# A change to a kernel

A Trainium2 kernel in Tile. Each change is traced through the code before it is run; then its result is given, and at the end why.

## The inputs

From the reference program:

~~~python
D_MODEL = 1024
BATCH = 1
SEQ = 512
DEPTH = 1
CHUNK = 64
EPS = 1e-6
D_A = D_MODEL
CONV_A = 3
D_B = D_MODEL
LRU_HEADS = 16
LRU_BW = D_B // LRU_HEADS
CONV_B = 4
LRU_C = 8.0
D_C = D_MODEL
RWKV_HEAD = 64
RWKV_HEADS = D_C // RWKV_HEAD
R_W = 64
R_A = 64
R_V = 32
R_G = 128
LNX_EPS = RWKV_HEAD * 1e-5
D_FF = 4 * D_MODEL
N_BRANCH = 3
COLS_A = 3 * D_A
COLS_B = 2 * D_B
COLS_GATE = N_BRANCH * D_MODEL
COLS_C = 3 * D_C + R_W + R_A + R_G
N_IN = COLS_A + COLS_B + COLS_GATE + COLS_C
DEPTH_2 = 2
GRID_W = 64
Q_BLOCK = 128
ROPE_THETA = 10000.0
MLA_HEADS = 8
MLA_Q_LORA = 512
MLA_KV_LORA = 256
MLA_NOPE = 64
MLA_ROPE = 32
MLA_V = 64
GQA_Q_HEADS = 8
GQA_KV_HEADS = 2
GQA_HEAD_DIM = 64
DIFF_HEADS = 8
DIFF_QK = 64
DIFF_V = 2 * DIFF_QK
REL_BUCKETS = 32
REL_MAX_DIST = 128
MOE_GROUPS = 4
MOE_EXPERTS_PER_GROUP = 8
MOE_EXPERTS = MOE_GROUPS * MOE_EXPERTS_PER_GROUP
MOE_TOP_K = 2
MOE_HIDDEN = 512
MOE_BLOCK = 128
AB_IN = sum(AB_SPLITS)
C_OUT = DIFF_HEADS * DIFF_V
def setup_inputs(seed=0):
    out = dict(first_inputs(seed))
    for name, value in second_inputs(seed + 1).items():
        if name != "x":
            out[name + "_2"] = value
    return out
def setup_inputs(seed=0):
    import zlib
    import numpy as np
    out = dict(_drawn_inputs(seed))
    spreads = {}
    factors = {'merge_b': 8.0,
     'lru_conv_b': 5.93,
     'lru_ba': 8.0,
     'lru_bi': 8.0,
     'rwkv_w2': 8.0,
     'rwkv_a0': 3.889,
     'rwkv_a2': 3.914,
     'rwkv_kk': 3.74,
     'rwkv_ka': 3.554,
     'rwkv_lnx_g': 3.142,
     'rwkv_lnx_b': 8.0,
     'norm_mix_2': 8.0,
     'norm_ffn_2': 4.076,
     'ab_q_a_norm_2': 8.0,
     'ab_w_qb_2': 3.135,
     'ab_kv_a_norm_2': 8.0,
     'ab_mla_qn_2': 8.0,
     'ab_mla_kn_2': 8.0,
     'ab_gqa_qn_2': 8.0,
     'ab_gqa_kn_2': 8.0,
     'c_qn_2': 8.0,
     'c_kn_2': 8.0,
     'c_lam_q1_2': 6.641,
     'c_lam_k1_2': 3.791,
     'c_lam_q2_2': 5.016,
     'c_lam_k2_2': 200.0,
     'c_subln_2': 8.0,
     'moe_b_group_2': 5.707,
     'moe_b_expert_2': 7.805}
    for name, (base, spread) in spreads.items():
        noise = np.random.default_rng([zlib.crc32(name.encode()), seed]).standard_normal(out[name].shape)
        drawn = base * np.exp(spread * noise) if base else spread * noise
        out[name] = __import__('jax').numpy.asarray(drawn.astype(out[name].dtype))
    for name, factor in factors.items():
        out[name] = (out[name] * factor).astype(out[name].dtype)
    return out
~~~

## The kernel

This version passes the check below. Parts that the changes do not touch are left out, as marked.

~~~python
import math
from contextlib import ExitStack
import numpy as np
import concourse.bass as bass
import concourse.tile as tile
from concourse import mybir
F32 = mybir.dt.float32
F32R = mybir.dt.float32r
I32 = mybir.dt.int32
AF = mybir.ActivationFunctionType
ALU = mybir.AluOpType
AX = mybir.AxisListType
PSUM = bass.MemoryType.PSUM
DRAM = bass.MemoryType.DRAM
P = 128
T = 512
# ... lines 17 to 22 stand in the diff
_VECS = ["norm1_g", "merge_ba", "merge_bb", "merge_bc", "ca0", "ca1", "ca2", "cb0", "cb1", "cb2", "cb3",
         "lru_conv_b", "lru_ba", "lru_bi", "lru_a_param", "mu_r", "mu_k", "mu_v", "rwkv_w0", "rwkv_a0",
         "rwkv_kk", "rwkv_ka", "rwkv_rk", "rwkv_lnx_g", "rwkv_lnx_b", "norm2_g"]
VI = {n: i for i, n in enumerate(_VECS)}
def _chan(v):
# ... lines 28 to 34 left out
def lay_out_first(i):
    g = lambda n: np.asarray(i[n])
    vec = {n: g(n)[0] for n in ["norm1_g", "lru_conv_b", "lru_ba", "lru_bi", "lru_a_param", "rwkv_w0", "rwkv_a0",
                                "rwkv_kk", "rwkv_ka", "rwkv_lnx_g", "rwkv_lnx_b", "norm2_g"]}
# ... lines 39 to 51 left out
    for j in range(NJ):
        for o in (base, base + D, base + 2 * D, D, 2 * D, 0, 3 * D, 4 * D, 5 * D, 6 * D, 7 * D):
            order.append(np.arange(o + j * P, o + (j + 1) * P))
    win = np.stack([np.ascontiguousarray(w_in[:, o]).reshape(NJ, P, P).transpose(1, 0, 2).reshape(P, D) for o in order])
    bd = []
    for n in ("lru_wa", "lru_wi"):
# ... lines 58 to 62 left out
        bd.append(b)
    return dict(
        x=np.ascontiguousarray(g("x")[0]), pv=pv, mul=mul, win=win,
        lru_w=np.ascontiguousarray(np.stack(bd, axis=1)),
        w2a2=np.ascontiguousarray(np.concatenate([g("rwkv_w2")[0], g("rwkv_a2")[0]], axis=0)),
# ... lines 68 to 73 left out
def shape_constants():
# ... lines 75 to 78 left out
    s, t = np.meshgrid(np.arange(L), np.arange(L), indexing="ij")
    m = np.concatenate([(s < t), (s <= t)], axis=1).astype(np.float32)
    mask = np.tile(m, (4, 1))
    reset = np.zeros((P, NCH, L + 1), np.float32)
# ... lines 83 to 86 left out
def split3(nc, hi, lo, full, eng_lo=None):
    nc.scalar.activation(hi, full, AF.Copy)
    (eng_lo or nc.vector).tensor_tensor(lo, full, hi.bitcast(F32), op=ALU.subtract)
# ... lines 90 to 93 left out
def row_squares(nc, K, ss, x, b, half, eng=None, junk=None):
    if eng is not None:
# ... lines 96 to 98 left out
    nc.scalar.activation(K.junk, x[:, b, half * T:(half + 1) * T], AF.Square, accum_out=ss[:, b, half:half + 1])
def inv_rms(nc, K, ss, b, n=D, eps=1e-6, scale=None):
    v = K.small.tile([P, 1], F32, tag="nv", name="nv", bufs=4)
    nc.vector.tensor_tensor(v, ss[:, b, 0:1], ss[:, b, 1:2], op=ALU.add)
    if scale is not None:
        nc.vector.tensor_scalar(v, v, scale, scale, op0=ALU.mult, op1=ALU.mult)
    nc.vector.tensor_scalar(v, v, 1.0 / n, eps, op0=ALU.mult, op1=ALU.add)
    r = K.small.tile([P, 1], F32, tag="nr", name="nr", bufs=8)
    nc.gpsimd.tensor_tensor(r, v, K.mhalf, op=ALU.pow)
    return r
def sums(K, name):
    return K.small.tile([P, 4, 2], F32, tag="ss" + name, name="ss" + name)
def weights(nc, K, src):
    raw = K.wp.tile([P, D], F32, tag="raw", name="raw", bufs=3)
    nc.sync.dma_start(raw, src)
# ... lines 114 to 122 left out
def channels(nc, K, ps, xn, gain, shift=None):
    for k in range(NJ):
        pt = to_channels(nc, K, ps, xn, k)
        if shift is None:
            nc.scalar.activation(K.hh[:, k], pt, AF.Copy, scale=gain(k))
            nc.vector.scalar_tensor_tensor(K.hl[:, k], pt, gain(k), K.hh[:, k].bitcast(F32), op0=ALU.mult, op1=ALU.subtract)
        else:
            nc.scalar.activation(K.hh[:, k], pt, AF.Identity, scale=gain(k), bias=shift(k))
            t = K.tmp.tile([P, T], F32, tag="lo", name="lo")
            nc.vector.scalar_tensor_tensor(t, pt, gain(k), K.hh[:, k].bitcast(F32), op0=ALU.mult, op1=ALU.subtract)
            nc.gpsimd.tensor_scalar(K.hl[:, k], t, 1.0, shift(k), op0=ALU.mult, op1=ALU.add)
def first_block(tc, K, d, stage=9, dbg=None):
# ... lines 135 to 138 left out
    pool2 = lambda name, bufs=1, **k: es2.enter_context(tc.tile_pool(name=name, bufs=bufs, **k))
    cst = pool2("cst1")
    ps = pool2("ps1", 3, space=PSUM)
    psx = pool2("psx1", 2, space=PSUM)
    psc = pool2("psc1", 1, space=PSUM)
    drp = pool2("drp", 2, space=DRAM)
    def load(shape, src, name, pl=cst, eng=nc.sync):
        t = pl.tile(shape, F32, name=name)
        eng.dma_start(t, src)
# ... lines 148 to 150 left out
    V = lambda n, j: pv[:, VI[n] * NJ + j: VI[n] * NJ + j + 1]
# ... lines 152 to 154 left out
    mask = load([P, 2 * L], d["mask"], "mask", eng=nc.scalar)
    reset = load([P, NCH * (L + 1)], d["reset"], "reset", eng=nc.scalar)
# ... lines 157 to 169 left out
    tp = pool2("tp", 2)
    der = {}
    def derive(name, *a, src, **k):
        t = cst.tile([P, NJ], F32, name="d_" + name)
        nc.vector.tensor_scalar(t, VV(src), *a, **k)
# ... lines 175 to 180 stand in the diff
    oml = cst.tile([P, 2], F32, name="oml")
    nc.vector.tensor_scalar(oml, mul, -1.0, 1.0, op0=ALU.mult, op1=ALU.add)
    sp = cst.tile([P, NJ], F32, name="sp")
    s_e = cst.tile([P, NJ], F32, name="s_e")
    s_y = cst.tile([P, NJ], F32, name="s_y")
# ... lines 186 to 204 left out
    nc.vector.memset(ecn, -EC / 16)
    ecp = cst.tile([P, 1], F32, name="ecp")
    nc.vector.memset(ecp, EC / 16)
    blk2 = cst.tile([P, 2], F32, name="blk2")
    nc.gpsimd.tensor_copy(blk2, blk[:, 0:P:64])
    blk2m = cst.tile([P, 2], F32, name="blk2m")
    nc.vector.tensor_scalar(blk2m, blk2, 1.0 / 64, None, op0=ALU.mult)
    cen = cst.tile([P, P], F32, name="cen")
    nc.vector.scalar_tensor_tensor(cen, blk, -1.0 / 64, ident, op0=ALU.mult, op1=ALU.add)
    def dense(idx, name):
        wh, wl = weights(nc, K, d["win"][idx])
        wh, wl = (t.rearrange("p (k f) -> p k f", f=P) for t in (wh, wl))
        o = ps.tile([P, T], F32, tag="mm", name="d_" + name)
        for k in range(NJ):
            mm3(nc, o, wh[:, k], wl[:, k], hh[:, k], hl[:, k], k == 0, k == NJ - 1)
        return o
    def shift(out, src, mu, om):
        nc.scalar.activation(out, src, AF.Copy, scale=om)
        nc.vector.scalar_tensor_tensor(out[:, 1:], src[:, :T - 1], mu, out[:, 1:], op0=ALU.mult, op1=ALU.add)
    xwa = cst.tile([P, T], F32, name="xwa")
    o = dense(0, "xwa")
    shift(xwa, o, mul[:, 0:1], oml[:, 0:1])
    nc.scalar.activation(xwa[:64], xwa[:64], AF.Tanh)
    xg = cst.tile([P, T], F32, name="xg")
    o = dense(1, "xg")
    shift(xg, o, mul[:, 1:2], oml[:, 1:2])
    nc.scalar.activation(xg, xg, AF.Tanh, scale=0.5)
    nc.vector.tensor_scalar(xg, xg, 0.5, 0.5, op0=ALU.mult, op1=ALU.add)
    NB = 2
    vz = [cst.tile([P, NCH, NB, 64], F32, name=f"vz{i}") for i in range(2)]
    psr = psc.tile([P, 2, NB, 64], F32, name="psr")
    nc.vector.memset(psr, 0.0)
    mt = {}
    m_t = {}
    def wtile(name, n=T):
        return tp.tile([P, n], F32, tag="t", name=name, bufs=K.nt)
    def wpart(src, name):
# ... lines 242 to 312 stand in the diff
        nc.vector.tensor_tensor(bv, bo, vs, op=ALU.mult)
        MT = rk.tile([P, NCH, 2 * L], F32, tag="MT", name="MT")
        BK = rk.tile([P, NCH, 64], F32, tag="BK", name="BK")
        for hb in range(2):
            pm = psx.tile([P, 8, 2 * L], F32, tag="x", name="pm")
            for c8 in range(8):
                c = hb * 8 + c8
                for h in range(2):
                    q = slice(64 * h, 64 * h + 64)
                    nc.tensor.matmul(pm[q, c8], bk[q, c].rearrange("p a l -> p (a l)"),
                                     ar[q, c].rearrange("p a l -> p (a l)"), start=True, stop=True,
                                     tile_position=(64 * h, 64 * h))
            nc.vector.tensor_tensor(MT[:, hb * 8:hb * 8 + 8], pm, mask.unsqueeze(1).to_broadcast([P, 8, 2 * L]), op=ALU.mult)
# ... lines 326 to 331 stand in the diff
                c = hb * 8 + c8
                for h in range(2):
                    q = slice(64 * h, 64 * h + 64)
# ... lines 335 to 340 stand in the diff
                c = hb * 8 + c8
                for h in range(2):
                    q = slice(64 * h, 64 * h + 64)
                    o = slice(64 * h + 32, 64 * h + 64)
                    nc.tensor.matmul(pb[o, c8], vs[q, c * L:(c + 1) * L], cen[q, q], start=True, stop=True,
                                     tile_position=(64 * h, 64 * h + 32))
# ... lines 347 to 352 stand in the diff
            for h in range(2):
                q = slice(64 * h, 64 * h + 64)
# ... lines 355 to 360 stand in the diff
                c = hb * 8 + c8
                for h in range(2):
                    o = slice(64 * h, 64 * h + 32)
                    o2 = slice(64 * h + 32, 64 * h + 64)
                    nc.tensor.matmul(pb[o, c8], MT[o2, c, 0:L], st["vz"][o2, c, jj], start=True, stop=True,
                                     tile_position=(64 * h + 32, 64 * h))
            for h in range(2):
                o = slice(64 * h, 64 * h + 32)
                nc.scalar.activation(st["vz"][o, hb * 8:hb * 8 + 8, jj], pb[o], AF.Copy)
        st["AM"].append(AM)
        st["ar"].append(ar)
        st["MT"].append(MT)
        st["BK"].append(BK)
        st["bv"].append(bv)
    def solve(st):
        n = NB * 2 * NCH
        at = tp.tile([n, L, L], F32, tag="at", name="at", bufs=1)
        xt = tp.tile([n, L, L], F32, tag="xt", name="xt", bufs=1)
        tm = tp.tile([n, L * L // 4 + 16], F32, tag="tm", name="tm", bufs=1)
        nc.sync.dma_start(at, st["ad"].rearrange("j h c s t -> (j h c) s t"))
        nc.gpsimd.memset(xt, 0.0)
        nc.gpsimd.memset(xt.rearrange("p s t -> p (s t)")[:, 0:L * L:L + 1], 1.0)
        for t in range(L - 1, 0, -1):
            w = L - t
            m = tm[:, :t * w].rearrange("p (s c) -> p s c", c=w)
            nc.vector.tensor_tensor(m, at[:, 0:t, t:t + 1].to_broadcast([n, t, w]),
                                    xt[:, t:t + 1, t:].to_broadcast([n, t, w]), op=ALU.mult)
            nc.vector.tensor_tensor(xt[:, 0:t, t:], xt[:, 0:t, t:], m, op=ALU.add)
        nc.sync.dma_start(st["td"].rearrange("j h c s t -> (j h c) s t"), xt)
        for jj in range(NB):
            TT = rk.tile([P, NCH, L], F32, tag="TT", name="TT", bufs=2)
            for h in range(2):
                for i in range(2):
                    nc.sync.dma_start(TT[64 * h + L * i:64 * h + L * i + L], st["td"][jj, h].rearrange("c s t -> s c t"))
# ... lines 395 to 400 stand in the diff
            for c in range(NCH):
                for h in range(2):
                    q = slice(64 * h, 64 * h + 64)
                    o = slice(64 * h + 32 * (c % 2), 64 * h + 32 * (c % 2) + 32)
# ... lines 405 to 410 stand in the diff
                    c = hb * 8 + c8
                    for h in range(2):
                        o = slice(64 * h, 64 * h + 32)
                        nc.tensor.matmul(pt[o, c8], TT[o, c], st["vz"][o, c, jj], start=True, stop=True, tile_position=(64 * h, 64 * h))
                for h in range(2):
                    o = slice(64 * h, 64 * h + 32)
                    nc.scalar.activation(st["vz"][o, hb * 8:hb * 8 + 8, jj], pt[o], AF.Copy)
    def chain(st):
        Vz = st["vz"]
        u0 = None
        ys = [psx.tile([P, T], F32, tag="y", name="y") for _ in range(NB)]
        heads = [(jj, h, slice(64 * h, 64 * h + 64)) for jj in range(NB) for h in range(2)]
        for c in range(NCH):
            uv = Vz[:, c]
            if c:
                for jj, h, q in heads:
                    nc.tensor.matmul(psr[64 * h:64 * h + 32, 0, jj], st["MT"][jj][q, c, 0:L], u0[q, jj], start=True, stop=True,
                                     tile_position=(64 * h, 64 * h))
                uv = tp.tile([P, NB, 64], F32, tag="uv", name="uv")
                nc.vector.tensor_tensor(uv, psr[:, 0], Vz[:, c], op=ALU.add)
            if c < NCH - 1:
                for jj, h, q in heads:
                    nc.tensor.matmul(psr[q, 1, jj], st["BK"][jj][q, c], uv[q, jj], start=True, stop=True,
                                     tile_position=(64 * h, 64 * h))
                un = tp.tile([P, NB, 64], F32, tag="un", name="un")
                wl = st["wl"][:, :, c:c + 1].to_broadcast([P, NB, 64])
                if c:
                    nc.vector.tensor_tensor(un, psr[:, 1], u0, op=ALU.add)
                    nc.vector.tensor_tensor(un, un, wl, op=ALU.mult)
                else:
                    nc.vector.tensor_tensor(un, psr[:, 1], wl, op=ALU.mult)
            for jj, h, q in heads:
                oo = ys[jj][q, c * L:(c + 1) * L]
                if c:
                    nc.tensor.matmul(oo, u0[q, jj], st["ar"][jj][q, c, 1], start=True, stop=False, tile_position=(64 * h, 64 * h))
# ... lines 446 to 469 stand in the diff
        return t
    def abg(j):
        i0 = 2 + 11 * j + 3
# ... lines 473 to 488 stand in the diff
        nc.scalar.activation(xb[:, 3:], o, AF.Copy)
        u = wtile("u")
        nc.gpsimd.tensor_scalar(u, xb[:, 3:], V("cb3", j), V("lru_conv_b", j), op0=ALU.mult, op1=ALU.add)
        for t in range(3):
            nc.vector.scalar_tensor_tensor(u, xb[:, t:t + T], V(f"cb{t}", j), u, op0=ALU.mult, op1=ALU.add)
        lru_w = tp.tile([P, 2, P], F32, tag="lruw", name="lruw")
        nc.scalar.dma_start(lru_w, d["lru_w"][:, :, j])
        ga = psx.tile([P, T], F32, tag="x", name="ga")
        nc.tensor.matmul(ga, lru_w[:, 0], u, start=True, stop=True)
        tg = wtile("tg")
        nc.scalar.activation(tg, ga, AF.Tanh, scale=0.5, bias=DV("hlru_ba", j))
        gi = psx.tile([P, T], F32, tag="x", name="gi")
        nc.tensor.matmul(gi, lru_w[:, 1], u, start=True, stop=True)
        ti = wtile("ti")
        nc.scalar.activation(ti, gi, AF.Tanh, scale=0.5, bias=DV("hlru_bi", j))
        nc.vector.scalar_tensor_tensor(u, ti, 1.0, u, op0=ALU.add, op1=ALU.mult)
        aa = wtile("aa")
        nc.scalar.activation(aa, tg, AF.Exp, scale=sp4n[:, j:j + 1], bias=sp4n[:, j:j + 1])
        for _ in range(3):
            nc.scalar.activation(aa, aa, AF.Square)
        nc.scalar.activation(tg, tg, AF.Tanh, scale=sp4[:, j:j + 1], bias=sp4[:, j:j + 1])
        nc.scalar.activation(ti, aa, AF.Square)
        nc.vector.scalar_tensor_tensor(tg, ti, 1.0, tg, op0=ALU.add, op1=ALU.mult)
        nc.scalar.activation(tg, tg, AF.Sqrt, scale=0.0625)
        nc.vector.memset(tg[:, 0:1], 0.25)
# ... lines 514 to 519 stand in the diff
        nc.gpsimd.tensor_scalar(g2_, g2_, math.sqrt(2 / math.pi) * 0.044715, math.sqrt(2 / math.pi), op0=ALU.mult, op1=ALU.add)
        nc.vector.tensor_tensor(g2_, g2_, o, op=ALU.mult)
# ... lines 522 to 563 stand in the diff
    for j in range(NJ):
        nc.scalar.activation(hh[:, j], m_t[j], AF.Copy, scale=0.5)
        nc.vector.scalar_tensor_tensor(hl[:, j], m_t[j], 0.5, hh[:, j].bitcast(F32), op0=ALU.mult, op1=ALU.subtract)
    es2.close()
    x = K.x = K.es.enter_context(tc.tile_pool(name="xp", bufs=1, reuse_waits="tile")).tile([P, 4, D], F32, name="x")
    K.tmp = K.es.enter_context(tc.tile_pool(name="tmp", bufs=2, reuse_waits="tile"))
    K.es_gm = ExitStack()
# ... lines 571 to 582 left out
    nc.scalar.dma_start(fg, d["final_g"].unsqueeze(0).to_broadcast([P, D]))
# ... lines 584 to 586 left out
    def tick():
        n_tick[0] += 1
        for _ in range(1 + n_tick[0] % 2):
            next(side, None)
    def rows_product(w, n, lhs, first_row=0, accs=(psa, psa), done=None):
        for half in range(2):
            acc = [accs[half].tile([P, T], F32, tag="acc" if accs[half] is psa else "mm", name="acc") for _ in range(4)]
# ... lines 594 to 616 left out
    if stage == 2:
        nc.sync.dma_start(dbg["xo"].rearrange("(b p) f -> p b f", p=P), x)
# ... lines 619 to 636 left out
    def final(b, half):
# ... lines 638 to 641 left out
        if half:
            r1 = inv_rms(nc, K, s1, b)
            r2 = inv_rms(nc, K, s2, b, scale=r1)
            nc.vector.tensor_scalar(xn[:, b], xn[:, b], r1, r2, op0=ALU.mult, op1=ALU.mult)
            K.r1.append(r1)
    K.r1 = []
# ... lines 648 to 651 left out
    for g in range(4):
        nxt = up(g + 1) if g < 3 else None
        if g == 3:
            for _ in side:
# ... lines 656 to 658 left out
    if stage == 3:
        nc.sync.dma_start(dbg["xo"].rearrange("(b p) f -> p b f", p=P), x)
# ... lines 661 to 673 left out
def second_constants():
    t = np.arange(T)
    mc, ms = _rope(t, 32)
    rc, rs = _rope(t // 64, 32)
    cc, cs = _rope(t % 64, 32)
    return dict(rope_m=np.ascontiguousarray(np.stack([_tok(mc), _tok(ms)], 1)),
                rope_g=np.ascontiguousarray(np.stack([_tok(np.stack([rc, cc], 1)), _tok(np.stack([rs, cs], 1))], 1)))
# ... lines 681 to 708 left out
def ada(tc, K, d, tp, ps):
# ... lines 710 to 712 left out
    th = K.small.tile([P, NJ], F32, tag="cth", name="cth")
    nc.scalar.activation(th, cond, AF.Tanh, scale=0.5)
    nc.vector.tensor_scalar(th, th, 0.5, 0.5, op0=ALU.mult, op1=ALU.add)
    nc.vector.tensor_tensor(cond, cond, th, op=ALU.mult)
    ab = K.cg.tile([P, 2 * 6 * NJ], F32, name="adab")
    nc.scalar.dma_start(ab, d["ada_b"])
    K.norms = K.cg.tile([P, 4 * NJ], F32, name="norms")
    nc.scalar.dma_start(K.norms, d["norms"])
    ones = K.ones
    K.mod = []
    for l in range(2):
        mod = K.cg.tile([P, 6, NJ], F32, name=f"mod{l}")
        for q in range(6):
            acc = tp.tile([P, D], F32, tag="adac", name="adac", bufs=2)
            for k in range(NJ):
                yield
# ... lines 729 to 738 left out
        K.mod.append(mod)
# ... lines 740 to 744 left out
def row_half(nc, K, o, out, col, h):
    for k in range(4):
        nc.tensor.matmul(o[:, k * P:(k + 1) * P], col[:, 4 * h + k:4 * h + k + 1].to_broadcast([P, P]), K.ident, start=True, stop=True)
# ... lines 748 to 750 left out
        row_half(nc, K, ps.tile([P, T], F32, tag="mm", name="rowp"), out, col, h)
def open_wp(tc, K, l):
    K.es_wp = ExitStack()
    K.wp = K.es_wp.enter_context(tc.tile_pool(name=f"wp{l}", bufs=2, side="right", reuse_waits="tile"))
# ... lines 755 to 757 left out
def ab_constants(tc, K, d, gm):
    nc = tc.nc
    c = K.ab = Ctx()
    def load(shape, src, name):
        t = gm.tile(shape, F32, name=name)
        nc.sync.dma_start(t, src)
# ... lines 764 to 766 left out
    rot = load([P, 256], d["ab_rot"].to_broadcast([P, 256]), "rot")
# ... lines 768 to 774 left out
    for z in range(2):
        nc.gpsimd.tensor_tensor(c.tm[:, z], rope_m[:, z].unsqueeze(2).to_broadcast([P, 4, 4, 16]),
                                rm.unsqueeze(1).to_broadcast([P, 4, 4, 16]), op=ALU.mult)
        for a in range(2):
            nc.gpsimd.tensor_tensor(c.tg[:, z, a], rope_g[:, z, :, a].unsqueeze(2).to_broadcast([P, 4, 6, 16]),
                                    rg[:, a].unsqueeze(1).to_broadcast([P, 4, 6, 16]), op=ALU.mult)
def piece(nc, K, src, gate=None):
    n = src.shape[-1]
    raw = K.wp.tile([P, D], F32, tag="raw", name="raw", bufs=3)[:, :n]
    nc.sync.dma_start(raw, src)
    if gate is not None:
        m = gate.shape[-1]
        rv = raw.rearrange("p (q f) -> p q f", f=m)
        nc.gpsimd.tensor_tensor(rv, rv, gate.unsqueeze(1).to_broadcast([P, n // m, m]), op=ALU.mult)
# ... lines 789 to 792 left out
def tok_product(nc, K, psa, w, n, kper, nk, lhs, gate=None):
    acc = [psa.tile([P, T], F32, tag="acc", name="acc")[:, :n] for _ in range(4)]
    for i in range(nk // kper):
        wh, wl = piece(nc, K, w[i], gate)
# ... lines 797 to 806 left out
def pow_rows(nc, K, ss, n, eps, out):
    nc.vector.tensor_scalar(out, ss, 1.0 / n, eps, op0=ALU.mult, op1=ALU.add)
    nc.gpsimd.tensor_tensor(out, out, K.mhalf.to_broadcast(list(out.shape)), op=ALU.pow)
# ... lines 810 to 816 left out
def scores(nc, S, qT, kT, rows, t):
    kw = dict(tile_position=(rows.start, 0)) if rows.stop - rows.start <= 64 else {}
# ... lines 819 to 821 left out
def pipeline(n, stages):
    last = max(lag for lag, _ in stages)
# ... lines 824 to 827 left out
def attention_ab(tc, K, d, dbg=None):
# ... lines 829 to 844 left out
    nc.sync.dma_start(fg, d["final_g"].unsqueeze(0).to_broadcast([P, D]))
# ... lines 846 to 849 left out
    for b, a in enumerate(tok_product(nc, K, psa, d["ab_kvg"], 256, 4, NJ, hlhs)):
        nc.scalar.activation(gq[:, b, 8:12].rearrange("p (h q) e -> p h q e", q=2),
                             a[:, :128].rearrange("p (h e) -> p h e", e=64).unsqueeze(2).to_broadcast([P, 2, 2, 64]), AF.Copy)
        nc.scalar.activation(vg[:, b].rearrange("p h e -> p (h e)"), a[:, 128:], AF.Copy)
    def head_stats(t, nh, e, b, tag):
        sq = tp.tile([P, 16 * 96], F32, tag="sq", name="sq", bufs=1)[:, :nh * e]
        nc.scalar.activation(sq, t[:, b].rearrange("p h e -> p (h e)"), AF.Square)
        ss = K.small.tile([P, nh], F32, tag="ss" + tag, name="ss" + tag)
        nc.vector.tensor_reduce(ss, sq.rearrange("p (h e) -> p h e", e=e), axis=AX.X, op=ALU.add)
# ... lines 859 to 861 left out
    def head_scale(t, nh, e, b, rr):
        nc.vector.tensor_tensor(t[:, b], t[:, b], rr.unsqueeze(2).to_broadcast([P, nh, e]), op=ALU.mult)
    def rotate(t, tab, n, m):
        h = [t[:, :, 16 * i:16 * i + 16].rearrange("p (g m) f -> p g m f", m=m) for i in range(2)]
        f = lambda z, i: tab[:, z, i:2 * n:2].unsqueeze(2).to_broadcast([P, n, m, 16])
# ... lines 867 to 872 left out
        nc.vector.tensor_tensor(h[0], a, b_, op=ALU.subtract)
# ... lines 874 to 882 left out
    st = qk.tile([P, 2, 4], F32, name="st")
    sr = qk.tile([P, 2, 4], F32, name="sr")
    for b, a in enumerate(tok_product(nc, K, psa, d["ab_cq"], 512, 2, NJ, hlhs)):
        nc.scalar.activation(cq[:, b], a, AF.Copy)
        nc.scalar.activation(K.junk, cq[:, b], AF.Square, accum_out=st[:, 0, b:b + 1])
    for b, a in enumerate(tok_product(nc, K, psa, d["ab_ckv"], 288, 2, NJ, hlhs)):
        nc.scalar.activation(ckv[:, b], a, AF.Copy)
        nc.scalar.activation(K.junk[:, :256], ckv[:, b, :256], AF.Square, accum_out=st[:, 1, b:b + 1])
# ... lines 891 to 895 left out
    for k in range(6):
        src = cq[:, :, k * P:(k + 1) * P] if k < 4 else ckv[:, :, (k - 4) * P:(k - 3) * P]
        pt = ps.tile([P, T], F32, tag="mm", name="pt")
        for b in range(4):
            nc.tensor.transpose(pt[:, b * P:(b + 1) * P], src[:, b], K.ident)
        nc.scalar.activation(cth[:, k], pt, AF.Copy, scale=lng[:, k:k + 1])
        nc.vector.scalar_tensor_tensor(ctl[:, k], pt, lng[:, k:k + 1], cth[:, k].bitcast(F32), op0=ALU.mult, op1=ALU.subtract)
    row_of(nc, K, ps, K.grow, K.mod[l][:, 2])
    for b in range(4):
        nc.vector.scalar_tensor_tensor(x[:, b], x[:, b], K.r1[b], fg, op0=ALU.mult, op1=ALU.mult)
# ... lines 906 to 909 left out
    for i in range(2):
        for b, a in enumerate(tok_product(nc, K, psa, d[f"ab_qb{i}"], 384, 2, 4, clhs)):
            nc.scalar.activation(mq[:, b, 4 * i:4 * i + 4].rearrange("p h e -> p (h e)"), a, AF.Copy, scale=sr[:, 0, b:b + 1])
    for i in range(2):
        for b, a in enumerate(tok_product(nc, K, psa, d[f"ab_kvb{i}"], 512, 2, 2, vlhs)):
            a4 = a.rearrange("p (h e) -> p h e", e=128)
            nc.scalar.activation(mq[:, b, 8 + 4 * i:12 + 4 * i, 0:64], a4[:, :, :64], AF.Copy, scale=sr[:, 1, b:b + 1])
            nc.scalar.activation(va[:, b, 4 * i:4 * i + 4], a4[:, :, 64:], AF.Copy, scale=sr[:, 1, b:b + 1])
    for b in range(4):
        nc.gpsimd.tensor_copy(mq[:, b, 8:16, 64:96], ckv[:, b, 256:288].unsqueeze(1).to_broadcast([P, 8, 32]))
# ... lines 920 to 927 left out
    def heads_T(src, n, tag, scale):
        pt = pst.tile([P, T], F32, tag="t", name="ht")
        for b in range(4):
            nc.tensor.transpose(pt[:n, b * P:(b + 1) * P], src[:, b], K.ident)
        h = qt.tile([P, T], F32R, tag=tag + "h", name=tag + "h")
        lo = qt.tile([P, T], F32R, tag=tag + "l", name=tag + "l")
        nc.scalar.activation(h[:n], pt[:n], AF.Copy, scale=scale)
        nc.vector.scalar_tensor_tensor(lo[:n], pt[:n], scale, h[:n].bitcast(F32), op0=ALU.mult, op1=ALU.subtract)
# ... lines 936 to 962 left out
    def soft(n):
# ... lines 964 to 970 left out
        nc.scalar.activation(pr, S, AF.Exp, bias=nm, accum_out=s)
# ... lines 972 to 984 left out
    def values(n):
# ... lines 986 to 989 left out
        for k in range(4):
            for i in range(2):
                v = vg[:, k, j // 2] if j < 4 else va[:, k, 2 * (j - 4) + i]
                nc.tensor.matmul(o[64 * i:64 * i + 64], v, PTs[2 * j + i][:, k], start=k == 0, stop=k == 3, tile_position=(0, 64 * i))
        j = (j + 4) % 8
        nc.scalar.activation(K.hh[:, j], o, AF.Copy)
        nc.vector.tensor_tensor(K.hl[:, j], o, K.hh[:, j].bitcast(F32), op=ALU.subtract)
# ... lines 997 to 1002 left out
    K.es_gr = ExitStack()
    K.grow = K.es_gr.enter_context(tc.tile_pool(name=f"gr{l}", bufs=1, side="right", reuse_waits="tile")).tile([P, D], F32, name="grow")
# ... lines 1005 to 1007 left out
        K.ss = sums(K, "x")
# ... lines 1009 to 1022 left out
def lay_out_moe(i):
# ... lines 1024 to 1026 left out
    for l in range(2):
        w = np.concatenate([g("moe_w_group")[l], g("moe_w_expert")[l].transpose(1, 0, 2).reshape(D, NE)], 1)
        w = np.concatenate([w, np.zeros((D, 28), w.dtype)], 1)
        wr.append(w.reshape(NJ, P, 64).transpose(1, 0, 2))
        br.append(np.concatenate([g("moe_b_group")[l], g("moe_b_expert")[l].reshape(NE)]))
# ... lines 1032 to 1035 left out
    K.es_moe, K.es_ew = ExitStack(), ExitStack()
    K.cm = cm = K.es_moe.enter_context(tc.tile_pool(name=f"cm{l}", bufs=1, reuse_waits="tile"))
    K.ew = K.es_ew.enter_context(tc.tile_pool(name=f"ew{l}", bufs=K.new, reuse_waits="tile"))
# ... lines 1039 to 1042 left out
    K.moe = (load([P, P], d["mo_tri"], "tri"), load([P, 256 + 16 + 8 + 5 * NE], d["mo_c"], "mc"),
             load([P, NJ, 64], d["mo_wr"][l], "wr"), load([P, 36], d["mo_br"][l:l + 1].to_broadcast([P, 36]), "br"))
def moe(tc, K, d, l, dbg=None):
# ... lines 1046 to 1057 left out
    V, G_, S_ = nc.vector, nc.gpsimd, nc.scalar
# ... lines 1059 to 1061 left out
    shift = K.mod[l][:, 3]
# ... lines 1063 to 1100 left out
        V.tensor_reduce(mx, v, axis=AX.X, op=ALU.max)
        q = tl(m, n)
        V.tensor_tensor(q, v, bc(mx.unsqueeze(2), m, n), op=ALU.is_equal)
        V.tensor_tensor(q, q, bc(im8[:, :n].unsqueeze(1), m, n), op=ALU.mult)
        mn = tl(m)
        V.tensor_reduce(mn, q, axis=AX.X, op=ALU.min)
# ... lines 1107 to 1113 left out
    V.tensor_tensor(ohs, oh1, oh2, op=ALU.add)
# ... lines 1115 to 1128 left out
    V.tensor_scalar(far, rank, float(CAP), BIG, op0=ALU.is_ge, op1=ALU.mult)
    V.tensor_tensor(sl_, rank, bc(e64.unsqueeze(2), NE, 4), op=ALU.add)
    V.tensor_tensor(far, far, sl_, op=ALU.add)
# ... lines 1132 to 1134 left out
    V.tensor_tensor(prod, A, by(far), op=ALU.mult)
    V.tensor_reduce(slot, prod, axis=AX.X, op=ALU.add)
# ... lines 1137 to 1161 left out
    V.tensor_tensor(ge, lg, bc(gmx.unsqueeze(2), 4, 4), op=ALU.subtract)
    S_.activation(ge, ge, AF.Exp)
    gs = tl(4)
    V.tensor_reduce(gs, ge, axis=AX.X, op=ALU.add)
    e2 = tl(4, 4)
    V.tensor_tensor(e2, m2.rearrange("p (b g) -> p b g", g=4), m1.rearrange("p (b g) -> p b g", g=4), op=ALU.subtract)
    V.tensor_tensor(e2, e2, ohg, op=ALU.mult)
    d2 = tl(4)
    V.tensor_reduce(d2, e2, axis=AX.X, op=ALU.add)
    S_.activation(d2, d2, AF.Exp)
    gate = tl(2, 4, keep=True)
    V.scalar_tensor_tensor(gs, d2, 1.0, gs, op0=ALU.add, op1=ALU.mult)
# ... lines 1174 to 1190 left out
        row_half(nc, K, px.tile([P, T], F32, tag="c", name="rowp"), g2b, K.mod[l][:, 5], h)
# ... lines 1192 to 1196 left out
    V.tensor_scalar(nb, cnt, float(CAP), None, op0=ALU.is_gt)
# ... lines 1198 to 1200 left out
    V.tensor_tensor_scan(inc, nb, nb, 0.0, op0=ALU.add, op1=ALU.bypass)
    exc = tl(NE)
    V.tensor_tensor(exc, inc, nb, op=ALU.subtract)
# ... lines 1204 to 1214 left out
    V.tensor_tensor(sl_, rank, bc(exc.unsqueeze(2), NE, 4), op=ALU.add)
    V.tensor_scalar(far, rank, float(CAP), BIG, op0=ALU.is_lt, op1=ALU.mult)
    V.tensor_tensor(sl_, sl_, far, op=ALU.subtract)
    V.tensor_tensor(prod, A, by(sl_), op=ALU.mult)
    V.tensor_reduce(oslot, prod, axis=AX.X, op=ALU.add)
# ... lines 1220 to 1228 left out
    def pair(q, xe):
        es2 = (2 * q, 2 * q + 1)
        c0 = (q % 2) * P
# ... lines 1232 to 1235 left out
        ys = [wk.tile([P, T], F32, tag="y", name="y") for _ in range(2)]
# ... lines 1237 to 1295 left out
def overflow(tc, K, d, l, k_):
    nc = tc.nc
    V, G_, S_ = nc.vector, nc.gpsimd, nc.scalar
# ... lines 1299 to 1309 left out
    with tc.For_i(0, nb, 1) as it:
        with tc.tile_pool(name=f"ow{l}", bufs=6, reuse_waits="tile") as ow, \
                tc.tile_pool(name=f"ok{l}", bufs=1, reuse_waits="tile") as wk, \
# ... lines 1313 to 1378 left out
            ys = wk.tile([P, T], F32, name="ys")
# ... lines 1380 to 1407 left out
    return dict(c_oh=(np.arange(32)[:, None] == bk[None]).astype(np.float32))
# ... lines 1409 to 1419 left out
def bias_rows(tc, K, d, wtile, ps):
    nc = tc.nc
    drf = K.dram.tile([8, NR], F32, name="drf")
    K.drb = K.dram.tile([8, P, NR], F32, name="drb")
    rb = wtile("rb_")
# ... lines 1425 to 1435 left out
    V, S_ = nc.vector, nc.scalar
# ... lines 1437 to 1450 left out
    K.cc = gains, sub, nlam
def mixer_c(tc, K, d, dbg=None):
    nc = tc.nc
    V, G_, S_ = nc.vector, nc.gpsimd, nc.scalar
# ... lines 1455 to 1470 left out
            row_squares(nc, K, ss, x, b, 1, V, tp.tile([P, T], F32, tag="sq", name="j2"))
# ... lines 1472 to 1478 left out
    for gi in range(2):
        for wi, nm in ((0 + gi, "q"), (2 + gi, "k"), (4 + gi, "v")):
            t = qk.tile([P, 4, 512], F32, name=f"c{nm}{gi}")
            for b, a in enumerate(tok_product(nc, K, psa, d["c_w"][wi], T, 2, NJ, hlhs)):
# ... lines 1483 to 1488 left out
                sq = tp.tile([P, T], F32, tag="sq", name="sq")
# ... lines 1490 to 1513 left out
        S_.activation(h, pt, AF.Copy, scale=g)
        V.scalar_tensor_tensor(lo, pt, g, h.bitcast(F32), op0=ALU.mult, op1=ALU.subtract)
        return h, lo
    st = {}
    def prepare(h):
# ... lines 1519 to 1526 left out
        src = K.drb[h]
        nc.sync.dma_start(c.Tb, bass.AP(tensor=src.tensor, offset=src.offset + 127, ap=[[NR - 1, P], [1, 896]]))
        c.rs = K.small.tile([P, 4, 2], F32, tag="rs", name="rs", bufs=3)
# ... lines 1530 to 1553 left out
        V.scalar_tensor_tensor(c.A[b], pr[1], rho, pr[0], op0=ALU.mult, op1=ALU.add)
# ... lines 1555 to 1562 left out
    def values(n):
# ... lines 1564 to 1571 left out
        sq = tp.tile([P, T], F32, tag="sq", name="osq")
# ... lines 1573 to 1579 left out
        G_.tensor_tensor(c.on, c.on, rr.unsqueeze(2).to_broadcast([P, 4, P]), op=ALU.mult)
# ... lines 1581 to 1603 left out
        K = Ctx()
        K.es = es
        pool = lambda n, b, **k: es.enter_context(tc.tile_pool(name=n, bufs=b, **k))
        K.cg = cg = pool("cg", 1)
        K.small = pool("sm", 2)
        K.dram = pool("dr", 1, space=DRAM)
        K.nt = 13
        K.ident = cg.tile([P, P], F32, name="ident")
        nc.scalar.dma_start(K.ident, d["ident"])
        K.mhalf = cg.tile([P, 1], F32, name="mhalf")
        nc.gpsimd.memset(K.mhalf, -0.5)
        K.ones = cg.tile([P, P], F32, name="ones")
        nc.gpsimd.memset(K.ones, 1.0)
        hp = pool("hp", 1)
        K.hh = hp.tile([P, NJ, T], F32R, name="hh")
        K.hl = hp.tile([P, NJ, T], F32R, name="hl")
        K.junk = cg.tile([P, T], mybir.dt.bfloat16, name="junk")
        K.d = d
        K.new = 9
# ... lines 1623 to 1640 left out
~~~

## The check

Each version is built for the chip and then run in the instruction-level simulator with its race detector on. The run must end, and the outputs must be finite and agree with the reference within bounds. A version can fail by a data race, a semaphore race, a deadlock, NaN or inf, wrong values, a read of memory that it has not written, or a refusal by the build. The simulator fills memory that was never written with NaN and refuses most reads of bytes that still belong to an earlier tile. Tile gives a tile its slot at its first write; tiles of one tag take their slots in the order in which the code first writes them, while other ready work may be reordered; a deadlock over slots is found when the kernel is built. The race detector takes semaphore waits and drains, with what follows from them, as order. Queue order serves between TensorE's matmuls and transposes, except in the row-tile case below; on another engine it does not order a compute instruction's write after an earlier compute instruction's read, whatever the distance. It also counts as data races, when nothing orders them, two engines on one PSUM bank and 32-partition quadrant, reads included; two matmuls from different row tiles of one tiling mode into one bank and quadrant; and two Pool instructions in which different Q7 cores both read or both write the same 16 partitions, the cores being counted from each operand's start partition. A wait on an engine's compute instruction covers its earlier compute instructions. Most reads of SBUF or PSUM bytes last written under another tensor's name are refused, padding included.

## Change 1, to the kernel above

~~~diff
--- before.py
+++ after.py
@@ -17,6 +17,7 @@
 D = 1024
 NJ = D // P
 L = 32
+FIRST_ORDER = [(n[0], int(n[1])) for n in "r0 r1 a0 r2 r3 a1 c0 c1 a2 r4 r5 a3 c2 c3 a4 r6 r7 a5 c4 c5 a6 a7 c6 c7".split()]
 NCH = T // L
 EC = math.exp(-0.5)
 EXPC = [0.999999996092, 0.499999535483, 0.166657695363, 0.0416029888995, 0.00812701823242, 0.00107323449927]
@@ -175,6 +176,7 @@
         der[name] = t
     for n in ("mu_r", "mu_k", "mu_v"):
         derive("om" + n, -1.0, 1.0, src=n, op0=ALU.mult, op1=ALU.add)
+    derive("1rwkv_ka", -0.5, 1.0, src="rwkv_ka", op0=ALU.mult, op1=ALU.add)
     for n in ("merge_ba", "merge_bb", "merge_bc", "lru_ba", "lru_bi", "rwkv_w0", "rwkv_a0", "rwkv_ka"):
         derive("h" + n, 0.5, None, src=n, op0=ALU.mult)
     DV = lambda n, j: der[n][:, j:j + 1]
@@ -242,71 +244,80 @@
         t = tp.tile([P, src.shape[-1]], F32, tag="wj" + name, name=name)
         nc.scalar.dma_start(t, src)
         return t
-    def head_rsqrt(sq, w, c, op):
+    def head_sums(sq, w, c, op):
         a = psx.tile([P, 4, 2], F32, tag="x", name="hsum")
         for b in range(4):
             nc.tensor.matmul(a[:, b], sq[:, b * P:(b + 1) * P], w, start=True, stop=True)
         r = K.small.tile([P, 4, 2], F32, tag="hr", name="hr")
         nc.vector.tensor_scalar(r, a, c, None, op0=op)
         nc.gpsimd.tensor_tensor(r, r, K.mhalf.unsqueeze(1).to_broadcast([P, 4, 2]), op=ALU.pow)
+        nc.vector.tensor_copy(sq.rearrange("p (c l) -> p c l", l=64),
+                              r.rearrange("p b h -> p (b h)").unsqueeze(2).to_broadcast([P, 8, 64]))
+        return sq
+    def head_turn(rb):
         o = psx.tile([P, T], F32, tag="x", name="hrb")
-        rb = wtile("rb")
-        nc.vector.tensor_copy(rb.rearrange("p (c l) -> p c l", l=64),
-                              r.rearrange("p b h -> p (b h)").unsqueeze(2).to_broadcast([P, 8, 64]))
         for b in range(4):
             nc.tensor.transpose(o[:, b * P:(b + 1) * P], rb[:, b * P:(b + 1) * P], ident)
         return o
     def rkv(j, st):
         jj = j % NB
-        b = j // NB
         i0 = 2 + 11 * j
-        rs, ks, vs = wtile("rs"), wtile("ks"), wtile("vs")
-        for n, t, q in (("r", rs, 0), ("k", ks, 1), ("v", vs, 2)):
+        t_ = {}
+        def mixed(n, q):
             o = dense(i0 + q, n)
-            shift(t, o, V("mu_" + n, j), DV("ommu_" + n, j))
+            t_[n] = wtile(n + "s")
+            shift(t_[n], o, V("mu_" + n, j), DV("ommu_" + n, j))
         z = psx.tile([P, T], F32, tag="x", name="z")
         w2a2 = wpart(d["w2a2"][:, j * P:(j + 1) * P], "w2a2")
         nc.tensor.matmul(z, w2a2[:64], xwa[:64], start=True, stop=True)
         th = wtile("th")
         nc.scalar.activation(th, z, AF.Tanh, scale=0.5, bias=DV("hrwkv_w0", j))
-        th3 = th.rearrange("p (c l) -> p c l", l=L)
+        az = psx.tile([P, T], F32, tag="x", name="az")
+        nc.tensor.matmul(az, w2a2[64:], xwa[64:], start=True, stop=True, tile_position=(64, 0))
+        ta = wtile("ta")
+        nc.scalar.activation(ta, az, AF.Tanh, scale=0.5, bias=DV("hrwkv_a0", j))
+        mixed("k", 1)
+        ks = t_["k"]
+        sq = wtile("sq")
+        nc.scalar.activation(sq, ks, AF.Square, scale=V("rwkv_kk", j))
         wc = rk.tile([P, NCH, L + 1], F32, tag="wc", name="wc", bufs=1)
         wi = rk.tile([P, NCH, L + 1], F32, tag="wi", name="wi", bufs=1)
         f2 = lambda t: t.rearrange("p c l -> p (c l)")
-        y = wtile("y")
-        y3 = y.rearrange("p (c l) -> p c l", l=L)
+        y3 = th.rearrange("p (c l) -> p c l", l=L)
         q = wc[:, :, 1:]
         nc.gpsimd.memset(wc[:, :, 0:1], 0.0)
-        nc.gpsimd.tensor_scalar(y, th, -0.5 * EC, -0.5 * EC, op0=ALU.mult, op1=ALU.add)
+        nc.gpsimd.tensor_scalar(th, th, -0.5 * EC, -0.5 * EC, op0=ALU.mult, op1=ALU.add)
         nc.vector.scalar_tensor_tensor(q, y3, EXPC[4] / EXPC[5], y3, op0=ALU.add, op1=ALU.mult)
         for n in (3, 2, 1, 0):
             nc.vector.scalar_tensor_tensor(q, q, EXPC[n] / EXPC[5], y3, op0=ALU.add, op1=ALU.mult)
         nc.vector.tensor_scalar(q, q, EXPC[5], 1.0, op0=ALU.mult, op1=ALU.add)
+        yield
+        mixed("r", 0)
+        rs = t_["r"]
+        rb = head_sums(sq, blk2, 1e-24, ALU.max)
         nc.vector.tensor_tensor_scan(f2(wc), f2(wc), reset, 0.0, op0=ALU.mult, op1=ALU.add)
         nc.vector.reciprocal(wi, wc)
         nc.gpsimd.tensor_copy(st["wl"][:, jj], wc[:, :, L:L + 1].rearrange("p c l -> p (c l)"))
-        az = psx.tile([P, T], F32, tag="x", name="az")
-        nc.tensor.matmul(az, w2a2[64:], xwa[64:], start=True, stop=True, tile_position=(64, 0))
-        ta = wtile("ta")
-        nc.scalar.activation(ta, az, AF.Tanh, scale=0.5, bias=DV("hrwkv_a0", j))
         kp = wtile("kp")
-        nc.gpsimd.tensor_scalar(kp, ta, 1.0, DV("hrwkv_ka", j), op0=ALU.subtract, op1=ALU.mult)
-        nc.vector.scalar_tensor_tensor(kp, kp, 1.0, ks, op0=ALU.add, op1=ALU.mult)
-        sq = wtile("sq")
-        nc.scalar.activation(sq, ks, AF.Square, scale=V("rwkv_kk", j))
-        rn = head_rsqrt(sq, blk2, 1e-24, ALU.max)
-        kk = wtile("kk")
+        nc.gpsimd.tensor_scalar(kp, ta, DV("hrwkv_ka", j), DV("1rwkv_ka", j), op0=ALU.mult, op1=ALU.add)
+        nc.vector.tensor_tensor(kp, kp, ks, op=ALU.mult)
+        nc.gpsimd.tensor_scalar(ta, ta, 0.5, 0.5, op0=ALU.mult, op1=ALU.add)
+        yield
+        mixed("v", 2)
+        vs = t_["v"]
+        rn = head_turn(rb)
+        kk = ks
         nc.vector.scalar_tensor_tensor(kk, ks, V("rwkv_kk", j), rn, op0=ALU.mult, op1=ALU.mult)
         c3 = lambda t: t.rearrange("p (c l) -> p c l", l=L)
         ar = rk.tile([P, NCH, 2, L], F32, tag="ar", name="ar")
         bk = rk.tile([P, NCH, 2, L], F32, tag="bk", name="bk", bufs=1)
         nc.vector.scalar_tensor_tensor(ar[:, :, 0], c3(kk), -1.0, wc[:, :, 0:L], op0=ALU.mult, op1=ALU.mult)
         nc.gpsimd.tensor_tensor(ar[:, :, 1], c3(rs), wc[:, :, 1:], op=ALU.mult)
-        nc.gpsimd.tensor_scalar(ta, ta, 0.5, 0.5, op0=ALU.mult, op1=ALU.add)
         nc.vector.tensor_tensor(kk, kk, ta, op=ALU.mult)
         nc.vector.tensor_tensor(bk[:, :, 0], c3(kk), wi[:, :, 1:], op=ALU.mult)
         nc.gpsimd.tensor_tensor(bk[:, :, 1], c3(kp), wi[:, :, 1:], op=ALU.mult)
         nc.vector.scalar_tensor_tensor(kp, kp, V("rwkv_rk", j), rs, op0=ALU.mult, op1=ALU.mult)
+        yield
         bo = psx.tile([P, T], F32, tag="x", name="bo")
         nc.tensor.matmul(bo, blk, kp, start=True, stop=True)
         bv = rk.tile([P, T], F32, tag="bv", name="bv")
@@ -326,6 +337,7 @@
         for h in range(2):
             q = slice(64 * h, 64 * h + L)
             nc.sync.dma_start(st["ad"][jj, h].rearrange("c s t -> s c t"), MT[q, :, 0:L])
+        yield
         for hb in range(2):
             pb = psx.tile([P, 8, 64], F32, tag="x", name="pb")
             for c8 in range(8):
@@ -335,6 +347,7 @@
                     nc.tensor.matmul(pb[q, c8], bk[q, c].rearrange("p a l -> p (a l)"), ident[q, q], start=True, stop=True,
                                      tile_position=(64 * h, 64 * h))
             nc.scalar.activation(BK[:, hb * 8:hb * 8 + 8], pb, AF.Copy)
+        yield
         for hb in range(2):
             pb = psx.tile([P, 8, 64], F32, tag="x", name="pvt")
             for c8 in range(8):
@@ -347,6 +360,7 @@
             for h in range(2):
                 o = slice(64 * h + 32, 64 * h + 64)
                 nc.scalar.activation(st["vz"][o, hb * 8:hb * 8 + 8, jj], pb[o], AF.Copy)
+        yield
         AM = rk.tile([P, NCH // 2, 64], F32, tag="AM", name="AM", bufs=2)
         pb = psx.tile([P, 8, 64], F32, tag="x", name="pam")
         for c in range(NCH):
@@ -355,6 +369,7 @@
                 o = slice(64 * h + 32 * (c % 2), 64 * h + 32 * (c % 2) + 32)
                 nc.tensor.matmul(pb[o, c // 2], ar[q, c, 0], ident[q, q], start=True, stop=True, tile_position=(64 * h, o.start))
         nc.scalar.activation(AM, pb, AF.Copy)
+        yield
         for hb in range(2):
             pb = psx.tile([P, 8, 64], F32, tag="x", name="pmv")
             for c8 in range(8):
@@ -395,6 +410,8 @@
             st["TT"].append(TT)
     def apply_solved(st):
         for jj in range(NB):
+            if jj:
+                yield
             TT = st["TT"][jj]
             AM, MT = st["AM"][jj], st["MT"][jj]
             pt = [psx.tile([P, NCH // 2, L], F32, tag="x", name="pta") for _ in range(2)]
@@ -405,6 +422,7 @@
                     nc.tensor.matmul(pt[c % 2][q, c // 2], AM[o, c // 2], TT[o, c], start=True, stop=True, tile_position=(o.start, 64 * h))
             for i in range(2):
                 nc.vector.tensor_copy(MT[:, i:NCH:2, 0:L], pt[i])
+            yield
             for hb in range(2):
                 pt = psx.tile([P, 8, 64], F32, tag="x", name="ptm")
                 for c8 in range(8):
@@ -446,24 +464,36 @@
                 nc.tensor.matmul(oo, uv[q, jj], st["MT"][jj][q, c, L:], start=c == 0, stop=True, tile_position=(64 * h, 64 * h))
             u0 = un
         return ys
+    gc = {}
     def rwkv_out(j, st, y):
-        jj = j % NB
         ysb = wtile("ysb")
         nc.scalar.activation(ysb, y, AF.Copy)
         sq = wtile("sq")
         nc.scalar.activation(sq, ysb, AF.Square)
-        rn = head_rsqrt(sq, blk2m, 64 * 1e-5, ALU.add)
+        m_ = reload_m(j)
+        yield
+        rb = head_sums(sq, blk2m, 64 * 1e-5, ALU.add)
+        yield
+        rn = head_turn(rb)
         nc.vector.tensor_tensor(ysb, ysb, rn, op=ALU.mult)
         nc.gpsimd.tensor_scalar(ysb, ysb, V("rwkv_lnx_g", j), V("rwkv_lnx_b", j), op0=ALU.mult, op1=ALU.add)
-        nc.gpsimd.tensor_tensor(ysb, ysb, st["bv"][jj], op=ALU.add)
+        nc.gpsimd.tensor_tensor(ysb, ysb, st["bv"][j % NB], op=ALU.add)
         gg = psx.tile([P, T], F32, tag="x", name="gg")
         nc.tensor.matmul(gg, wpart(d["g2"][:, j * P:(j + 1) * P], "g2"), xg, start=True, stop=True)
         nc.vector.tensor_tensor(ysb, ysb, gg, op=ALU.mult)
-        t = gate(dense(2 + 11 * j + 10, "gc"), j, "c")
-        nc.vector.scalar_tensor_tensor(ysb, t, 1.0, ysb, op0=ALU.add, op1=ALU.mult)
-        if dbg and "qc" in dbg:
-            nc.sync.dma_start(dbg["qc"][j], ysb)
-        nc.gpsimd.tensor_tensor(m_t[j], m_t[j], ysb, op=ALU.add)
+        yield
+        while j not in gc:
+            yield
+        nc.vector.scalar_tensor_tensor(ysb, gc.pop(j), 1.0, ysb, op0=ALU.add, op1=ALU.mult)
+        nc.gpsimd.tensor_tensor(m_, m_, ysb, op=ALU.add)
+        m_t[j] = m_
+        if j < NJ - 2:
+            nc.sync.dma_start(dm[j], m_)
+    dm = K.dram.tile([NJ, P, T], F32, name="dm")
+    def reload_m(j):
+        m_ = wtile("m")
+        nc.sync.dma_start(m_, dm[j])
+        return m_
     def gate(o, j, n):
         t = wtile("gt" + n)
         nc.scalar.activation(t, o, AF.Tanh, scale=0.5, bias=DV("hmerge_b" + n, j))
@@ -473,16 +503,19 @@
         o = dense(i0, "c")
         cs = wtile("cs")
         nc.scalar.activation(cs, o, AF.Copy)
+        yield
         o = dense(i0 + 1, "x")
         cx = wtile("cx", T + 2)
         nc.gpsimd.memset(cx[:, 0:2], 0.0)
         nc.vector.tensor_tensor(cx[:, 2:], cs, o, op=ALU.mult)
         ya = wtile("ya")
-        nc.gpsimd.tensor_scalar(ya, cx[:, 2:], V("ca2", j), None, op0=ALU.mult)
+        nc.gpsimd.tensor_scalar(ya, cx[:, 2:], V("ca2", j), 0.0, op0=ALU.mult, op1=ALU.add)
         nc.vector.scalar_tensor_tensor(ya, cx[:, 0:T], V("ca0", j), ya, op0=ALU.mult, op1=ALU.add)
         nc.vector.scalar_tensor_tensor(ya, cx[:, 1:T + 1], V("ca1", j), ya, op0=ALU.mult, op1=ALU.add)
+        yield
         o = dense(i0 + 2, "b")
         nc.vector.tensor_tensor(ya, ya, o, op=ALU.mult)
+        yield
         o = dense(i0 + 3, "xb")
         xb = wtile("xb", T + 3)
         nc.gpsimd.memset(xb[:, 0:3], 0.0)
@@ -514,6 +547,7 @@
         nc.gpsimd.tensor_tensor(u, u, tg, op=ALU.mult)
         hb = wtile("hb")
         nc.vector.tensor_tensor_scan(hb, aa, u, 0.0, op0=ALU.mult, op1=ALU.add)
+        yield
         o = dense(i0 + 4, "gb")
         g2_ = wtile("gb2")
         nc.scalar.activation(g2_, o, AF.Square)
@@ -522,42 +556,72 @@
         nc.scalar.activation(g2_, g2_, AF.Tanh)
         nc.vector.scalar_tensor_tensor(g2_, g2_, 1.0, o, op0=ALU.add, op1=ALU.mult)
         nc.gpsimd.tensor_tensor(hb, hb, g2_, op=ALU.mult)
+        yield
         t = gate(dense(i0 + 5, "ga"), j, "a")
-        m_t[j] = wtile(f"m{j}")
-        nc.vector.scalar_tensor_tensor(m_t[j], t, 1.0, ya, op0=ALU.add, op1=ALU.mult)
+        m_ = wtile("m")
+        nc.vector.scalar_tensor_tensor(m_, t, 1.0, ya, op0=ALU.add, op1=ALU.mult)
         if dbg and "qa" in dbg:
-            nc.sync.dma_start(dbg["qa"][j], m_t[j])
+            nc.sync.dma_start(dbg["qa"][j], m_)
+        yield
         t = gate(dense(i0 + 6, "gb"), j, "b")
         nc.vector.scalar_tensor_tensor(hb, t, 1.0, hb, op0=ALU.add, op1=ALU.mult)
         if dbg and "qb" in dbg:
             nc.sync.dma_start(dbg["qb"][j], hb)
-        nc.gpsimd.tensor_tensor(m_t[j], m_t[j], hb, op=ALU.add)
+        nc.gpsimd.tensor_tensor(m_, m_, hb, op=ALU.add)
+        nc.sync.dma_start(dm[j], m_)
     def new_state(b):
         return dict(wl=rk.tile([P, NB, NCH], F32, tag="wl", name="wl", bufs=2), vz=vz[b % 2],
                     ad=drp.tile([NB, 2, NCH, L, L], F32, tag="ad", name="ad"),
                     td=drp.tile([NB, 2, NCH, L, L], F32, tag="td", name="td"),
                     ar=[], MT=[], BK=[], bv=[], AM=[], TT=[])
     sts = {}
-    NBT = NJ // NB
-    sts[0] = new_state(0)
-    for j in range(NB):
-        rkv(j, sts[0])
-    for b in range(NBT):
+    sides = []
+    def batch(b):
         st = sts[b]
         solve(st)
-        abg(NB * b)
-        apply_solved(st)
-        st["y"] = chain(st)
-        abg(NB * b + 1)
-        if b == 0 and "c_oh" in d:
+        for _ in range(6):
+            yield
+        yield from apply_solved(st)
+        yield
+        ys = chain(st)
+        for _ in range(6):
+            yield
+        for j in range(NB):
+            sides.append(rwkv_out(NB * b + j, st, ys[j]))
+            yield
+    def step():
+        for g in list(sides):
+            if next(g, sides) is sides:
+                sides.remove(g)
+    def rkv_(j):
+        if j % NB == 0:
+            sts[j // NB] = new_state(j // NB)
+        def rest():
+            yield from g
+            if j % NB == NB - 1:
+                sides.append(batch(j // NB))
+        g = rkv(j, sts[j // NB])
+        for i in range(3):
+            next(g)
+            if i < 2:
+                step()
+        sides.append(rest())
+        step()
+    def abg_(j):
+        for _ in abg(j):
+            step()
+        step()
+    def gc_(j):
+        gc[j] = gate(dense(2 + 11 * j + 10, "gc"), j, "c")
+        step()
+    for kind, j in FIRST_ORDER:
+        {"r": rkv_, "a": abg_, "c": gc_}[kind](j)
+        if (kind, j) == ("a", 1) and "c_oh" in d:
             bias_rows(tc, K, d, wtile, psx)
-        if b < NBT - 1:
-            sts[b + 1] = new_state(b + 1)
-            rkv(NB * (b + 1), sts[b + 1])
-        for j in range(NB):
-            rwkv_out(NB * b + j, st, st["y"][j])
-        if b < NBT - 1:
-            rkv(NB * (b + 1) + 1, sts[b + 1])
+    while sides:
+        step()
+    for j in range(NJ - 2):
+        m_t[j] = reload_m(j)
     if stage == 1:
         for j in range(NJ):
             nc.sync.dma_start(dbg["m"][j], m_t[j])
~~~

### Trace

**1. The hunks, in order.**
- `FIRST_ORDER`: the new list of work items: r0 r1 a0 r2 r3 a1 c0 c1 a2 r4 r5 a3 c2 c3 a4 r6 r7 a5 c4 c5 a6 a7 c6 c7.
- `derive("1rwkv_ka", ...)`: one more [128, 8] constant.
- `head_rsqrt` splits into `head_sums` (writes its result over `sq`) and `head_turn` (PSUM tag "x").
- `rkv` becomes a generator with seven yields. `th` and `ks` are reused in place, and `az`/`ta` move earlier.
- `apply_solved` gains yields.
- `rwkv_out` becomes a generator. It calls `reload_m(j)`, waits for `gc[j]`, and stores `dm[j]` again for j < 6.
- `dm` is a DRAM tile [8, 128, 512].
- `abg` becomes a generator with six yields. It ends with `nc.sync.dma_start(dm[j], m_)`.
- The driver is `batch`, `step`, `rkv_`, `abg_`, `gc_`, a drain loop, and reloads of m 0..5.

**2. `1rwkv_ka`.** The old value is (ta-1)·0.5ka+1 = 0.5ka·ta + (1-0.5ka). `derive(..., -0.5, 1.0)` gives 1-0.5ka. The algebra agrees. Both scalars are [P,1] fp32 in SBUF, and Pool touches no PSUM there.

**3. In-place reuse.** `th` is rewritten by Pool through its own bytes and then read as `y3`, one tile under one name. `kk = ks` is rewritten after `kp` and `sq` have read it. `head_sums` overwrites `sq` after four matmuls have read it. Tile records that write-after-read, so it generates the wait. `rb` holds eight blocks of 64 columns over 512, all written before `head_turn` transposes them. This closes.

**4. Counting the generator steps.**
- `rkv_` makes 3 calls of `step()`: two inside the loop, one after `sides.append(rest())`.
- `abg_` makes 7: six yields, then one after the end. `gc_` makes 1.
- `rest` takes 5 nexts: segment 4, BK, pvt, AM, pmv. On the fifth it appends `batch`, and the snapshot `list(sides)` delays that to the following step.
- `batch`: next 1 solves; 2 to 6 idle; 7 to 10 run `apply_solved`; 11 runs `chain`; 12 to 16 idle; 17 and 18 append the two `rwkv_out`; 19 ends.
- `rwkv_out`: next 1 evacuates `y` and runs `m_ = reload_m(j)`; 2 sums; 3 turns and does `gg`; 4 waits for `gc`.

**5. First trip, batch 0.** r0 uses steps 1-3, r1 4-6, a0 7-13. rest1 starts at step 6 and ends at 10, so batch 0 solves at 11. r2 uses 14-16, r3 17-19, a1 20-26. `apply_solved` occupies steps 17-20 and `chain` step 21. out0 is appended at step 27 (c0) and out1 at 28 (c1). out0 reloads `dm[0]` at step 28, after a0 stored it before step 13. out1 reloads `dm[1]` at step 29, after a1 stored it before step 26. Both loads follow their stores in the code, so Tile has a read-after-write dependency to wait on.

**6. AM slots (bufs=2).** AM2 is written at step 19. AM0 was last read in `apply_solved` jj=0 at step 17. AM3 is written at step 22, and AM1 was last read at step 19. No cycle.

**7. Tag "t" (13 slots) up to a2.** After step 29 gc0, gc1 and two triples (ysb, sq, m) are live: 8. a2's second segment adds cs, cx, ya: 11. When the LRU segment brings up to 5, out0 is finished and gc1, ysb, m remain: 8. That is inside 13.

**8. The rk slots.** `ar` and `bv` take the pool's default count, set in lines left out. r3's `ar` is written before chain 0 in the code, so four may be needed. The count is not printed, so no verdict rests on it.

**9. Middle trip, batch 1.** Does out3 reload after a3 stores?
- rest3's first next is step 19. Its fifth is step 23, inside a1, and appends batch 1.
- Batch 1 next 1 is step 24. a1 ends at 26 with next 3. c0 is 27 (4), c1 28 (5), a2 29-35 (6-12), r4 36-38 (13-15), r5 39-41 (16-18).
- At step 40 out2 is appended; at step 41 out3 is appended.
- out2's first next is step 41; `dm[2]` was stored before step 35. Good.
- out3's first next is step 42. That is the first `step()` inside a3, right after `nc.scalar.activation(cs, o, AF.Copy)` and its yield.

At that point only a3's first of seven segments has been emitted. The only initial store of `dm[3]` is a3's last line, `nc.sync.dma_start(dm[j], m_)`, just before step 48. So `nc.sync.dma_start(m_, dm[j])` with j = 3 precedes any write of `dm[3]` in the code.

**10. Does something close it?** The guard `while j not in gc: yield` would hold out3 back until c3 (step 50), but it stands three segments after `m_ = reload_m(j)`. Tile derives dependencies from traced order, so the later store becomes a write after this read; it cannot become the producer. `dm` is otherwise untouched before this: only rows 0, 1 and 2 have been written, and no line initialises row 3. The reload therefore reads 128×512 floats of DRAM that nothing wrote. The values then go into `nc.gpsimd.tensor_tensor(m_, m_, ysb, op=ALU.add)`, then `m_t[3]` and `dm[3]`, and on into `hh`.

**11. Later trips.** Batch 2 repeats it: rest5 ends at step 45, batch 2 starts at 46, out5 is appended at 63 and reloads at 64, the first step of a5 (64-70). Batch 3 starts at 68. out6 reloads at 85, well after a6 (73-79). out7 reloads at 86, the step after a7's store. So rows 3 and 5 are bad and the rest are good.

**12. End.** After the drain, m 0..5 are reloaded beside m6 and m7: 8 of 13 slots. PSUM tag "y": chain 1 at step 34 follows out1's evacuation at 29. This closes.

**13. Weighing.** The early reload of `dm[3]` is fixed by the emission order, so it happens on every schedule. The unseen rk count is only possible trouble. The forecast is a read of never-written DRAM, which would appear as NaN if it is let through; the unwritten read itself comes first.

Verdict before the run: it reads memory that it has not written, or goes out of bounds (chance of passing: 6 in 100).

### Result

The version produced NaN or inf.

~~~text
NonfiniteError: dm_350 has 65536 nan elements, 100%
~~~

## Trying a fix

Step 9 of the trace found this, and step 11 the same for row 5: out3 and out5 reload before a3 and a5 store. The 65536 nan elements, 100%, match one whole 128×512 row of dm. The reload has to follow the store in the code. Behind the `gc` guard it does, since every c item follows its a item.

~~~diff
--- before.py
+++ after.py
@@ -471,5 +471,4 @@
         sq = wtile("sq")
         nc.scalar.activation(sq, ysb, AF.Square)
-        m_ = reload_m(j)
         yield
         rb = head_sums(sq, blk2m, 64 * 1e-5, ALU.add)
@@ -485,4 +484,5 @@
         while j not in gc:
             yield
+        m_ = reload_m(j)
         nc.vector.scalar_tensor_tensor(ysb, gc.pop(j), 1.0, ysb, op0=ALU.add, op1=ALU.mult)
         nc.gpsimd.tensor_tensor(m_, m_, ysb, op=ALU.add)
~~~

`FIRST_ORDER` puts each c item after the a item of its index, so `gc[j]` exists only after `dm[j]` is stored, and Tile can make all eight reloads wait for that store. The step counts stay. Each m tile of tag "t" starts later and ends where it did, so no point needs more of the 13 slots. The remaining risk is a fault elsewhere, in the left-out lines or the interleaving, that the NaN stopped from showing. Chance of passing: 88 in 100.

The patched version passed the check.

The run confirms that the late reload removes the NaN in the simulator; the patched version was not run on a chip. It cures the fault: in the code, rows 3 and 5 are now reloaded after their stores. It gives up the early reload for all eight indices, six of which already came after their stores. The order rests on `FIRST_ORDER` placing each c item behind its a item, since the guard tests `gc` and not the store.

## Why change 1 failed

The rule is Tile's: emission order decides the producer, so outside a run-time loop a store traced after a read becomes a write after that read and cannot feed it. The kernel before the change kept `m_t[j]` in SBUF and called both `abg` of a batch before its `rwkv_out`. A chip would load whatever that DRAM held into `m_` and add `ysb` to it, so its results would be wrong too (not run).

The trace in hindsight. Steps 9 and 10 decided it, and they hold, as does step 11 for row 5. One detail of step 7 is false: a2 writes `cs` in its first segment, before step 29, so 9 tiles are live after step 29, and its second segment adds only `cx` and `ya`; the sum of 11 is unchanged.

Step 13 had the fault right but its form wrong: it expected the unwritten read to be reported before any NaN, and the report gives NaN in `dm` itself.

Step 8 left open the `rk` count in the left-out lines. The patched version keeps those slots and passed, which settles that doubt for the simulator.

To carry over. When straight-line calls become interleaved generators and a value moves through a DRAM tile, count the steps for every index, not only the first, and check that each reload is emitted after its store.
